# Transformer block: gated linear attention mixer, conv MLP, latent attention

A Trainium2 kernel in Tile, and a series of changes to it. Each change is traced through the code, then its result is given.

The kernel runs one token block of 1024 rows through a GLA-plus-convolution mixer, a convolutional MLP and an eight-head latent attention, with RMS norms and residuals between them. Each fp32 operand of a large product is split into an F32R high part and a low remainder, and `mm3` sums three products in PSUM. In `mixer`, the one-bank PSUM tiles are three "cm" slots for projections and five "g" slots for the GLA heads; per head `front` builds decayed queries and keys, `states` builds masked chunk scores and running states, and `outputs` adds the two contributions in one bank. Many intermediate activations go to DRAM tiles and come back by DMA. Tile gives slots at first writes and places the semaphore waits between engines, while the PE takes its own matmuls in program order.

## The inputs

The reference program's inputs, by name, type and shape:

~~~text
x: float32 [1, 1024, 1024]
norm_mix_pre: float32 [1, 1024]
norm_mix_post: float32 [1, 1024]
norm_ffn_pre: float32 [1, 1024]
norm_ffn_post: float32 [1, 1024]
w_in: float32 [1, 1024, 3104]
conv_a: float32 [1, 3, 512]
gate_up_fwd: float32 [1, 16, 256]
gate_bias_fwd: float32 [1, 256]
gate_up_bwd: float32 [1, 16, 256]
gate_bias_bwd: float32 [1, 256]
gla_head_norm: float32 [1, 128]
w_out: float32 [1, 1024, 1024]
w_up: float32 [1, 1024, 5632]
conv_ffn: float32 [1, 3, 5632]
w_down: float32 [1, 2816, 1024]
l0_norm_2: float32 [1024]
l0_w_in_2: float32 [1024, 1728]
l0_q_norm_2: float32 [384]
l0_w_uq_2: float32 [384, 1536]
l0_kv_norm_2: float32 [256]
l0_w_ukv_2: float32 [256, 2048]
l0_w_out_2: float32 [1024, 1024]
l1_norm_2: float32 [1024]
l1_w_in_2: float32 [1024, 4096]
l1_conv_w_2: float32 [3, 3072]
l1_conv_b_2: float32 [3072]
l1_filt_w1_2: float32 [33, 64]
l1_filt_b1_2: float32 [64]
l1_filt_w2_2: float32 [64, 64]
l1_filt_b2_2: float32 [64]
l1_filt_w3_2: float32 [64, 64]
l1_filt_b3_2: float32 [64]
l1_filt_w4_2: float32 [64, 4096]
l1_filt_freq_2: float32 [64]
l1_filt_bias_2: float32 [2, 1024]
l1_w_out_2: float32 [1024, 1024]
final_norm_2: float32 [1024]
~~~

## The kernel

This version passes the check below.

~~~python
import math
from contextlib import ExitStack
import concourse.bass as bass
import concourse.tile as tile
from concourse import mybir
from concourse.masks import make_identity
from concourse._compat import with_exitstack
F32 = mybir.dt.float32
F32R = mybir.dt.float32r
I32 = mybir.dt.int32
AF = mybir.ActivationFunctionType
ALU = mybir.AluOpType
AX = mybir.AxisListType
PSUM = bass.MemoryType.PSUM
DRAM = bass.MemoryType.DRAM
P = 128
L = 1024
D = 1024
NB = L // P
KT = D // P
D_CONV = 512
GLA_HEADS = 4
DK = 64
DV = 128
CHUNK = 64
NCH = L // CHUNK
D_FF = 2816
FF_T = D_FF // P
EPS = 1e-6
HEADS = 8
NOPE = 128
ROPE = 64
VD = 128
Q_RANK = 384
KV_RANK = 256
QT = Q_RANK // P
KVT = KV_RANK // P
SCALE = (NOPE + ROPE) ** -0.5
OFF_GB, OFF_GC, OFF_GV = 0, 512, 1024
OFF_Q, OFF_K, OFF_V, OFF_GO, OFF_LR = 1536, 1792, 2048, 2560, 3072
UNITS = ((0, 1, 2), (3, 4, 5), (6, 7))
class Block:
    def __init__(self, tc, a):
        self.tc, self.nc, self.a = tc, tc.nc, a
    def pool(self, ctx, name, bufs=1, **kw):
        return ctx.enter_context(self.tc.tile_pool(name=name, bufs=bufs, reuse_waits="tile", **kw))
    def psum(self, name="ps"):
        return self.ps.tile([P, 1024], F32, tag="ps", name=name)
    def bank(self, tag, name):
        return self.ps.tile([P, 512], F32, tag=tag, name=name)
    def split(self, src, hi, lo, scale=None):
        nc = self.nc
        if scale is None:
            nc.scalar.copy(hi, src)
            nc.vector.tensor_tensor(lo, src, hi.bitcast(F32), ALU.subtract)
        else:
            nc.scalar.activation(hi, src, AF.Copy, scale=scale)
            nc.vector.scalar_tensor_tensor(lo, src, scale, hi.bitcast(F32), ALU.mult, ALU.subtract)
    def mm3(self, out, lh, ll, rh, rl, start, stop):
        mm = self.nc.tensor.matmul
        mm(out, lh, rh, start=start, stop=False)
        mm(out, lh, rl, start=False, stop=False)
        mm(out, ll, rh, start=False, stop=stop)
    def rstd(self, ss, n, w=1):
        nc = self.nc
        ms = self.small.tile([P, 8], F32, tag="ms", name="ms")
        nc.vector.tensor_scalar(ms[:, :w], ss, 1.0 / n, EPS, ALU.mult, ALU.add)
        r = self.small.tile([P, 8], F32, tag="rstd", name="rstd")
        nc.gpsimd.tensor_tensor(r[:, :w], ms[:, :w], self.mhalf[:, :w], ALU.pow)
        return r
    def sumsq(self, src, junk):
        ss = self.small.tile([P, 1], F32, tag="ss", name="ss")
        self.nc.scalar.activation(junk, src, AF.Square, accum_out=ss)
        return ss
    def rows(self, *srcs):
        held = []
        def get():
            held.extend(self.row(s) for s in srcs if len(held) < len(srcs))
            return held
        return get
    def row(self, src, tag="grow", bufs=2):
        g = self.pp.tile([P, src.shape[-1]], F32, tag=tag, name="grow", bufs=bufs)
        self.nc.sync.dma_start(g, src.partition_broadcast(P))
        return g
    def weight(self, src, kt, m, view=None, pool=None):
        nc = self.nc
        v = lambda t: t[:, :kt * m].rearrange("p (k m) -> p k m", k=kt)
        raw = v(self.wp.tile([P, 1024], F32, tag="wr", name="wr"))
        if view is None:
            nc.sync.dma_start(raw, src.rearrange("(k p) m -> p k m", p=P))
        else:
            for k in range(kt):
                nc.sync.dma_start(view(raw[:, k]), src[k])
        pool, bufs = (pool, KT) if pool else (self.wp, 3)
        hi = v(pool.tile([P, 1024], F32R, tag="wh", name="wh", bufs=bufs))
        lo = v(pool.tile([P, 1024], F32R, tag="wl", name="wl", bufs=bufs))
        self.split(raw, hi, lo)
        return hi, lo
    def cm_half(self, ps, w, j, m=P):
        for k in range(KT):
            self.mm3(ps[:m], w[0][:, k], w[1][:, k], self.xh[j][:, k], self.xl[j][:, k], k == 0, k == KT - 1)
    def chan_major(self, src, m=P):
        w = self.weight(src, KT, m)
        ps = self.psum("ps_cm")
        for j in range(2):
            self.cm_half(ps[:, j * 512:(j + 1) * 512], w, j, m)
        return ps
    def norm(self, xb, g, hn):
        r = self.rstd(self.sumsq(xb, hn), D)
        self.nc.vector.scalar_tensor_tensor(hn, xb, r[:, :1], g, ALU.mult, ALU.mult)
    def to_x(self, hn, b):
        ps = self.psum("ps_t")
        for k in range(KT):
            self.nc.tensor.transpose(ps[:, k * P:(k + 1) * P], hn[:, k * P:(k + 1) * P], self.ident)
        s = slice((b % 4) * P, (b % 4 + 1) * P)
        self.split(ps.rearrange("p (k t) -> p k t", k=KT), self.xh[b // 4][:, :, s], self.xl[b // 4][:, :, s])
    def drain(self, n=None):
        while self.pending and n != 0:
            self.pending.pop(0)()
            n = None if n is None else n - 1
    def stream(self, ks, fetch, mult, post, name):
        seq = [(u, x) for u in range(len(UNITS)) for x in range(len(ks))]
        ahead = 2
        ops = {f: fetch(UNITS[f[0]], ks[f[1]]) for f in seq[:ahead]}
        at = 0
        for u, unit in enumerate(UNITS):
            x = 0
            while x < len(ks):
                n = ahead if x == 0 else 1
                for f in seq[at + ahead:at + ahead + n]:
                    if f not in ops:
                        ops[f] = fetch(UNITS[f[0]], ks[f[1]])
                if x == 0:
                    self.drain(len(UNITS[u - 1]) if u else 0)
                    ps = [self.psum(name) for _ in unit]
                for i in range(len(unit)):
                    for y in range(x, x + n):
                        mult(ps[i], ops[u, y], i, unit[i], y == 0, y == len(ks) - 1)
                x, at = x + n, at + n
                self.drain(1)
            self.drain()
            steps = [post(b, p_) for b, p_ in zip(unit, ps)]
            self.pending = [f for fs in zip(*steps) for f in fs]
    def outproj(self, act, w, order, post):
        def fetch(unit, k):
            n = len(unit) * P
            raw = self.sp.tile([P, 3 * P], F32, tag="ar", name="ar", bufs=3)[:, :n]
            self.nc.sync.dma_start(raw, act[k * P:(k + 1) * P, unit[0] * P:unit[0] * P + n])
            ah = self.pp.tile([P, 3 * P], F32R, tag="ah", name="ah", bufs=3)
            al = self.pp.tile([P, 3 * P], F32R, tag="al", name="al", bufs=3)
            self.split(raw, ah[:, :n], al[:, :n])
            return (ah, al) + tuple(t[:, 0] for t in w(k))
        def mult(ps, ops, i, b, first, last):
            ah, al, wh, wl = ops
            s = slice(i * P, (i + 1) * P)
            for j in range(2):
                c = slice(j * 512, (j + 1) * 512)
                self.mm3(ps[:, c], ah[:, s], al[:, s], wh[:, c], wl[:, c], first, last)
        self.stream(order, fetch, mult, post, "ps_o")
    def setup(self):
        nc, c, a = self.nc, self.const, self.a
        self.ident = c.tile([P, P], F32, name="ident")
        make_identity(nc, self.ident)
        self.identr = c.tile([P, P], F32R, name="identr")
        nc.vector.tensor_copy(self.identr, self.ident)
        self.mhalf = c.tile([P, 8], F32, name="mhalf")
        nc.vector.memset(self.mhalf, -0.5)
    def columns(self):
        nc, c, a = self.nc, self.const, self.a
        rows = self.pp.tile([P, 2, P], F32, tag="rows", name="rows")
        nc.vector.memset(rows, 0.0)
        nc.sync.dma_start(rows[:88, 0], a["conv_ffn"][0, 0:2].rearrange("w (t p) -> (w t) p", p=P))
        nc.sync.dma_start(rows[88:100, 0], a["conv_a"][0].rearrange("w (t p) -> (w t) p", p=P))
        nc.sync.dma_start(rows[100:104, 0, :DK], a["gate_bias_fwd"].rearrange("o (h p) -> (o h) p", p=DK))
        nc.sync.dma_start(rows[100:104, 0, DK:], a["gate_bias_bwd"].rearrange("o (h p) -> (o h) p", p=DK))
        nc.sync.dma_start(rows[104:105, 0], a["gla_head_norm"])
        nc.sync.dma_start(rows[:44, 1], a["conv_ffn"][0, 2:3].rearrange("w (t p) -> (w t) p", p=P))
        ps = self.psum("ps_cols")
        for i in range(2):
            nc.tensor.transpose(ps[:, i * P:(i + 1) * P], rows[:, i], self.ident)
        cols = c.tile([P, 2 * P], F32, name="cols")
        nc.vector.tensor_copy(cols, ps[:, :2 * P])
        cf = lambda w, t: cols[:, w * 44 + t:w * 44 + t + 1] if w < 2 else cols[:, P + t:P + t + 1]
        self.conv_ffn = cf
        self.conv_a = lambda w, t: cols[:, 88 + w * 4 + t:88 + w * 4 + t + 1]
        self.gate_bias = lambda h: cols[:, 100 + h:101 + h]
        self.head_norm = cols[:, 104:105]
    def mixer_in(self):
        nc, a = self.nc, self.a
        with ExitStack() as ctx:
            pp = self.pp = self.pool(ctx, "p0")
            self.ps = self.pool(ctx, "ps0", bufs=2, space=PSUM)
            xs, hs = {}, {}
            def load(b):
                xs[b] = pp.tile([P, D], F32, tag="xb", name="xb", bufs=4)
                nc.sync.dma_start(xs[b], a["x"][0, b * P:(b + 1) * P])
            def norm(b):
                hs[b] = pp.tile([P, D], F32, tag="hn", name="hn", bufs=2)
                self.norm(xs[b], g, hs[b])
            load(0)
            wv = pp.tile([P, KT, 512], F32, name="wv")
            wvh = pp.tile([P, KT, 512], F32R, name="wvh")
            wvl = pp.tile([P, KT, 512], F32R, name="wvl")
            src = a["w_in"][0].rearrange("(k p) c -> p k c", p=P)[:, :, OFF_V:OFF_V + 512]
            g = self.row(a["norm_mix_pre"][0], bufs=1)
            for k in range(0, KT, 2):
                nc.sync.dma_start(wv[:, k:k + 2], src[:, k:k + 2])
            load(1)
            norm(0)
            self.to_x(hs[0], 0)
            for k in range(KT):
                self.split(wv[:, k], wvh[:, k], wvl[:, k])
            for b in range(NB):
                if b + 2 < NB:
                    load(b + 2)
                if b + 1 < NB:
                    norm(b + 1)
                    self.to_x(hs[b + 1], b + 1)
                ps = self.bank("v", "ps_v")
                s = slice((b % 4) * P, (b % 4 + 1) * P)
                for k in range(KT):
                    self.mm3(ps, self.xh[b // 4][:, k, s], self.xl[b // 4][:, k, s], wvh[:, k], wvl[:, k], k == 0, k == KT - 1)
                nc.scalar.copy(self.vt[:, b], ps)
            self.columns()
    def mixer(self):
        nc, tc, a = self.nc, self.tc, self.a
        w_in = a["w_in"][0]
        vt = self.vt
        with ExitStack() as ctx:
            pp = self.pp = self.pool(ctx, "p1")
            self.ps = self.pool(ctx, "ps1", bufs=3, space=PSUM)
            def gbank(name):
                return self.ps.tile([P, 512], F32, tag="g", name=name, bufs=5)
            def halves(off, m=P):
                w = self.weight(w_in[:, off:off + m], KT, m)
                for j in range(2):
                    ps = self.bank("cm", "ps_cm")
                    self.cm_half(ps, w, j, m)
                    yield j, slice(j * 512, (j + 1) * 512), ps
            lr3 = pp.tile([96, L], F32R, tag="lr3", name="lr3")
            raw = self.wp.tile([P, 1024], F32, tag="wr", name="wr")[:, :KT * 32].rearrange("p (k m) -> p k m", k=KT)
            nc.sync.dma_start(raw, w_in[:, OFF_LR:OFF_LR + 32].rearrange("(k p) m -> p k m", p=P))
            whl = self.wp.tile([P, 1024], F32R, tag="wh", name="wh")[:, :KT * 64].rearrange("p (k m) -> p k m", k=KT)
            self.split(raw, whl[:, :, :32], whl[:, :, 32:])
            for j in range(2):
                c = slice(j * 512, (j + 1) * 512)
                ps = self.bank("cm", "ps_cm")
                for k in range(KT):
                    for x in (self.xh, self.xl):
                        nc.tensor.matmul(ps[:64], whl[:, k], x[j][:, k], start=x is self.xh and k == 0,
                                         stop=x is self.xl and k == KT - 1)
                lr = pp.tile([32, 512], F32, tag="sc", name="lr", bufs=2)
                nc.scalar.copy(lr, ps[32:64])
                nc.vector.tensor_tensor(lr, ps[:32], lr, ALU.add)
                nc.scalar.copy(lr3[0:32, c], lr)
                nc.vector.tensor_tensor(lr3[32:64, c], lr, lr3[0:32, c].bitcast(F32), ALU.subtract)
                nc.scalar.copy(lr3[64:96, c], lr)
            graw = pp.tile([32, 512], F32, tag="sc", name="graw", bufs=2)
            nc.vector.memset(graw, 0.0)
            gv = graw.rearrange("r (h e d) -> r h e d", h=GLA_HEADS, e=2)
            nc.sync.dma_start(gv[0:16, :, 0], a["gate_up_fwd"][0].rearrange("r (h d) -> r h d", h=GLA_HEADS))
            nc.sync.dma_start(gv[16:32, :, 1], a["gate_up_bwd"][0].rearrange("r (h d) -> r h d", h=GLA_HEADS))
            g3 = pp.tile([96, 512], F32R, tag="g3", name="g3")
            nc.scalar.copy(g3[0:32], graw)
            nc.scalar.copy(g3[32:64], graw)
            nc.vector.tensor_tensor(g3[64:96], graw, g3[0:32].bitcast(F32), ALU.subtract)
            ones = pp.tile([P, 2, CHUNK], F32, name="ones")
            nc.gpsimd.memset(ones, 1.0)
            for e, sgn in enumerate((1, -1)):
                for r in (slice(0, 64), slice(64, P)):
                    nc.gpsimd.affine_select(out=ones[r, e], in_=ones[r, e], pattern=[[sgn, CHUNK]], compare_op=ALU.is_ge,
                                            fill=0.0, base=0, channel_multiplier=-sgn)
            mask = pp.tile([P, 2, CHUNK], I32, name="mask")
            nc.vector.tensor_copy(mask, ones)
            smask = pp.tile([P, NCH, CHUNK], F32, name="smask")
            nc.vector.memset(smask, 1.0)
            nc.vector.memset(smask[:64, :, 0:1], 0.0)
            nc.vector.memset(smask[64:, :, CHUNK - 1:CHUNK], 0.0)
            sm = smask.rearrange("p c i -> p (c i)")
            sz = pp.tile([P, 2, 4, CHUNK], F32, name="sz")
            nc.gpsimd.memset(sz, 0.0)
            dd = {}
            def evac(nm, t, off, func, scale=1.0):
                d = dd[nm, t] = self.dram.tile([P, L], F32, name=f"{nm}d{t}")
                for j, c, ps in halves(off + t * P):
                    ev = pp.tile([P, 512], F32, tag="ev", name="ev", bufs=2)
                    nc.scalar.activation(ev, ps, func, scale=scale)
                    nc.sync.dma_start(d[:, c], ev)
            def qk(t):
                evac("q", t, OFF_Q, AF.Copy, DK ** -0.5)
                evac("k", t, OFF_K, AF.Copy)
            def conv(t):
                gc = pp.tile([P, L], F32, tag="cv", name="cv")
                for j, c, ps in halves(OFF_GC + t * P):
                    nc.scalar.copy(gc[:, c], ps)
                for j, c, ps in halves(OFF_GV + t * P):
                    nc.vector.tensor_tensor(gc[:, c], ps, gc[:, c], ALU.mult)
                acc = pp.tile([P, L], F32, tag="ca", name="ca")
                nc.scalar.activation(acc, gc, AF.Copy, scale=self.conv_a(1, t))
                nc.vector.scalar_tensor_tensor(acc[:, 1:], gc[:, :-1], self.conv_a(0, t), acc[:, 1:], ALU.mult, ALU.add)
                nc.vector.scalar_tensor_tensor(acc[:, :-1], gc[:, 1:], self.conv_a(2, t), acc[:, :-1], ALU.mult, ALU.add)
                for j, c, ps in halves(OFF_GB + t * P):
                    ev = pp.tile([P, 512], F32, tag="ev", name="ev", bufs=2)
                    nc.vector.tensor_tensor(ev, ps, acc[:, c], ALU.mult)
                    nc.sync.dma_start(self.y1[t * P:(t + 1) * P, c], ev)
            c3 = lambda t: t.rearrange("p (c i) -> p c i", c=NCH)
            half = [slice(0, 512), slice(512, 1024)]
            def front(h):
                t1 = pp.tile([P, L], F32, tag="t1", name="t1")
                la = pp.tile([P, L], F32, tag="la", name="la")
                for c in half:
                    ps = gbank("ps_g")
                    nc.tensor.matmul(ps, g3[:, h * P:(h + 1) * P], lr3[:, c], start=True, stop=True)
                    nc.scalar.activation(t1[:, c], ps, AF.Abs, bias=self.gate_bias(h))
                    nc.vector.tensor_scalar(la[:, c], ps, self.gate_bias(h), 0.0, ALU.add, ALU.min)
                nc.scalar.activation(t1, t1, AF.Exp, scale=-1.0)
                nc.scalar.activation(t1, t1, AF.Ln, bias=1.0)
                nc.vector.tensor_tensor(la, la, t1, ALU.subtract)
                cum = pp.tile([P, L], F32, tag="t1", name="cum")
                nc.vector.tensor_tensor_scan(cum[:64], sm[:64], la[:64], 0.0, ALU.mult, ALU.add)
                nc.vector.tensor_tensor_scan(cum[64:, ::-1], sm[64:, ::-1], la[64:, ::-1], 0.0, ALU.mult, ALU.add)
                e1 = pp.tile([P, L], F32, tag="e1", name="e1", bufs=2)
                e2 = pp.tile([P, L], F32, tag="e2", name="e2")
                e3 = pp.tile([P, L], F32, tag="la", name="e3")
                dec = self.small.tile([P, NCH], F32, tag="dec", name="dec", bufs=2)
                cc = c3(cum)
                lf, lb = cc[:64, :, CHUNK - 1:CHUNK], cc[64:, :, 0:1]
                iv = 1.0 / 16.0
                nc.vector.tensor_tensor(c3(e3)[:64], lf.to_broadcast([64, NCH, CHUNK]), cc[:64], ALU.subtract)
                nc.vector.tensor_tensor(c3(e3)[64:], lb.to_broadcast([64, NCH, CHUNK]), cc[64:], ALU.subtract)
                nc.scalar.activation(e3, e3, AF.Exp, scale=iv)
                nc.scalar.activation(e2, cum, AF.Exp, scale=-iv)
                nc.scalar.activation(e1, cum, AF.Exp, scale=iv)
                nc.scalar.activation(dec[:64].rearrange("p (c o) -> p c o", o=1), lf, AF.Exp, scale=iv)
                nc.scalar.activation(dec[64:].rearrange("p (c o) -> p c o", o=1), lb, AF.Exp, scale=iv)
                qk2 = []
                r = slice((h % 2) * 64, (h % 2 + 1) * 64)
                for nm in ("q", "k"):
                    t = pp.tile([P, L], F32, tag=nm + "2", name=nm + "2")
                    nc.sync.dma_start(t[:64], dd[nm, h // 2][r])
                    nc.sync.dma_start(t[64:], dd[nm, h // 2][r])
                    qk2.append(t)
                q2, k2 = qk2
                nc.vector.tensor_tensor(e3, e3, k2, ALU.mult)
                nc.vector.tensor_tensor(e2, e2, k2, ALU.mult)
                nc.vector.tensor_tensor(e1, e1, q2, ALU.mult)
                return e1, e2, e3, dec
            def states(h, qin, kin, kout, dec):
                hv = slice(h * DV, (h + 1) * DV)
                kt = pp.tile([P, NB, P], F32, tag="kt", name="kt")
                kv = pp.tile([P, NCH, DV], F32, tag="kv", name="kv")
                kv4 = kv.rearrange("p (b e) d -> p b e d", e=2)
                for g in (0, 1):
                    ps = gbank("ps_kt")
                    for b in range(4):
                        nc.tensor.transpose(ps[:, b * P:(b + 1) * P], kout[:, (g * 4 + b) * P:(g * 4 + b + 1) * P], self.ident)
                    nc.scalar.copy(kt[:, g * 4:g * 4 + 4].rearrange("p b d -> p (b d)"), ps)
                sc = []
                for g in (0, 1):
                    pkv = [gbank("ps_kv") for _ in range(2)]
                    for b in range(4):
                        for e in (0, 1):
                            r = slice(e * 64, (e + 1) * 64)
                            nc.tensor.matmul(pkv[e][:, b * DV:(b + 1) * DV], kt[r, g * 4 + b], vt[r, g * 4 + b, hv], start=True, stop=True)
                    for e in (0, 1):
                        nc.scalar.copy(kv4[:, g * 4:g * 4 + 4, e], pkv[e].rearrange("p (b d) -> p b d", b=4))
                    for e in (0, 1):
                        ps = gbank("ps_s")[:, :4 * CHUNK].rearrange("p (b i) -> p b i", b=4)
                        r = slice(e * 64, (e + 1) * 64)
                        for c in range(8):
                            s = slice((g * 8 + c) * CHUNK, (g * 8 + c + 1) * CHUNK)
                            nc.tensor.matmul(ps[(c % 2) * 64:(c % 2 + 1) * 64, c // 2], kin[r, s], qin[r, s], start=True, stop=True)
                        nc.vector.copy_predicated(sz[:, e], mask[:, e:e + 1].to_broadcast([P, 4, CHUNK]), ps)
                    t = pp.tile([P, 4, CHUNK], F32, tag="sc", name="sc", bufs=2)
                    nc.vector.tensor_tensor(t, sz[:, 0], sz[:, 1], ALU.add)
                    sc.append(t)
                st = pp.tile([P, NCH, DV], F32, tag="st", name="st")
                nc.gpsimd.memset(st[:64, 0], 0.0)
                nc.gpsimd.memset(st[64:, NCH - 1], 0.0)
                for i in range(NCH - 1):
                    for lo, c, n in ((0, i, i + 1), (64, NCH - 1 - i, NCH - 2 - i)):
                        r = slice(lo, lo + 64)
                        nc.vector.scalar_tensor_tensor(st[r, n], st[r, c], dec[r, c:c + 1], kv[r, c], ALU.mult, ALU.add)
                return sc, st
            def outputs(h, qin, sc, st):
                hv = slice(h * DV, (h + 1) * DV)
                on = pp.tile([P, NB, DV], F32, tag="kt", name="on")
                for g in (0, 1):
                    po = gbank("ps_og")
                    for i in range(8):
                        r = slice((i % 2) * 64, (i % 2 + 1) * 64)
                        nc.tensor.matmul(po[r, (i // 2) * DV:(i // 2 + 1) * DV], sc[g][r, i // 2], vt[r, g * 4 + i // 2, hv],
                                         start=i < 2, stop=False, skip_group_check=True)
                    for i in range(8):
                        r, c = slice((i % 2) * 64, (i % 2 + 1) * 64), g * 8 + i
                        nc.tensor.matmul(po[r, (i // 2) * DV:(i // 2 + 1) * DV], qin[:, c * CHUNK:(c + 1) * CHUNK], st[:, c],
                                         start=False, stop=True, skip_group_check=True)
                    o = on[:, g * 4:g * 4 + 4]
                    nc.scalar.activation(o.rearrange("p b d -> p (b d)"), po, AF.Square)
                    ss = self.small.tile([P, 4], F32, tag="ss8", name="ss8", bufs=2)
                    nc.vector.reduce_sum(ss, o, axis=AX.X)
                    r4 = self.rstd(ss, DV, 4)
                    nc.vector.tensor_tensor(o, po.rearrange("p (b d) -> p b d", b=4),
                                            r4[:, :4].rearrange("p (b o) -> p b o", o=1).to_broadcast([P, 4, DV]), ALU.mult)
                for g in (0, 1):
                    ps = gbank("ps_ot")
                    for b in range(4):
                        nc.tensor.transpose(ps[:, b * P:(b + 1) * P], on[:, g * 4 + b], self.ident)
                    c = half[g]
                    sg = pp.tile([P, 512], F32, tag="sg", name="sg", bufs=1)
                    nc.sync.dma_start(sg, dd["go", h][:, c])
                    nc.vector.scalar_tensor_tensor(sg, ps, self.head_norm, sg, ALU.mult, ALU.mult)
                    nc.sync.dma_start(self.y1[D_CONV + h * P:D_CONV + (h + 1) * P, c], sg)
            go = lambda t: evac("go", t, OFF_GO, AF.Silu)
            qk(0)
            f = front(0)
            qk(1)
            go(0)
            go(1)
            go(2)
            go(3)
            for h in range(GLA_HEADS):
                with tc.high_priority():
                    sc, st = states(h, *f)
                    qin = f[0]
                    if h + 1 < GLA_HEADS:
                        f = front(h + 1)
                    outputs(h, qin, sc, st)
                conv(h)
    def residual(self, b, ps, x_in, x_out, rows):
        nc = self.nc
        g_post, g_pre = rows()
        t = self.tp.tile([P, D], F32, tag="t", name="t", bufs=3)
        xr = self.pp.tile([P, D], F32, tag="xr", name="xr", bufs=3)
        def scale():
            nc.sync.dma_start(xr, x_in[b * P:(b + 1) * P])
            r = self.rstd(self.sumsq(ps, t), D)
            nc.vector.scalar_tensor_tensor(t, ps, r[:, :1], g_post, ALU.mult, ALU.mult)
        def add():
            nc.vector.tensor_tensor(xr, t, xr, ALU.add)
            nc.sync.dma_start(x_out[b * P:(b + 1) * P], xr)
            self.norm(xr, g_pre, t)
        return scale, add, lambda: self.to_x(t, b)
    def conv_mlp(self):
        nc, a = self.nc, self.a
        w_up = a["w_up"][0]
        for i in range(FF_T):
            tiles = (i, FF_T + i)
            ws, pss = [], []
            for t in tiles:
                ws.append(self.weight(w_up[:, t * P:(t + 1) * P], KT, P))
                if i:
                    pss.append(self.psum("ps_cm"))
                    for j in range(2):
                        self.cm_half(pss[-1][:, j * 512:(j + 1) * 512], ws[-1], j)
            if not i:
                self.drain(2)
                pss = [self.psum("ps_cm") for _ in tiles]
                for j in range(2):
                    for w, ps in zip(ws, pss):
                        self.cm_half(ps[:, j * 512:(j + 1) * 512], w, j)
                    self.drain()
            acc = []
            for t, ps in zip(tiles, pss):
                y = self.pp.tile([P, L], F32, tag="yc", name="yc", bufs=6)
                nc.scalar.activation(y, ps, AF.Copy, scale=self.conv_ffn(1, t))
                nc.vector.scalar_tensor_tensor(y[:, 1:], ps[:, :-1], self.conv_ffn(0, t), y[:, 1:], ALU.mult, ALU.add)
                nc.vector.scalar_tensor_tensor(y[:, :-1], ps[:, 1:], self.conv_ffn(2, t), y[:, :-1], ALU.mult, ALU.add)
                acc.append(y)
            nc.scalar.activation(acc[0], acc[0], AF.Silu)
            nc.vector.tensor_tensor(acc[1], acc[0], acc[1], ALU.mult)
            nc.sync.dma_start(self.gd[i * P:(i + 1) * P], acc[1])
    def rope(self, x1, x2, o1, o2, cos, sin, tmp):
        tt = self.nc.vector.tensor_tensor
        tt(o1, x1, cos, ALU.mult)
        tt(tmp, x2, sin, ALU.mult)
        tt(o1, o1, tmp, ALU.subtract)
        tt(o2, x1, sin, ALU.mult)
        tt(tmp, x2, cos, ALU.mult)
        tt(o2, o2, tmp, ALU.add)
    def mla_in(self):
        nc, a, pp = self.nc, self.a, self.pp
        w = a["l0_w_in_2"]
        gq = self.row(a["l0_q_norm_2"], tag="gq", bufs=1)
        gkv = self.row(a["l0_kv_norm_2"], tag="gkv", bufs=1)
        cos = pp.tile([P, NB, 32], F32, name="cos")
        sin = pp.tile([P, NB, 32], F32, name="sin")
        nc.sync.dma_start(cos, a["cos"].rearrange("(b p) f -> p b f", p=P))
        nc.sync.dma_start(sin, a["sin"].rearrange("(b p) f -> p b f", p=P))
        ch, cl = self.ch, self.cl
        W = Q_RANK + KV_RANK + ROPE
        NC = QT + KVT
        def post(b, p_):
            kv = p_[:, 512:512 + KV_RANK]
            pe = p_[:, 512 + KV_RANK:512 + KV_RANK + ROPE]
            cn = pp.tile([P, NC * P + P], F32, tag="cn", name="cn", bufs=3)
            def norms():
                r1 = self.rstd(self.sumsq(p_[:, :Q_RANK], cn[:, :Q_RANK]), Q_RANK)
                r2 = self.rstd(self.sumsq(kv, cn[:, Q_RANK:NC * P]), KV_RANK)
                ro = cn[:, NC * P:]
                tmp = pp.tile([P, 32], F32, tag="rt", name="rt", bufs=2)
                self.rope(pe[:, :32], pe[:, 32:], ro[:, :32], ro[:, 32:64], cos[:, b], sin[:, b], tmp)
                nc.vector.tensor_copy(ro[:, 64:], ro[:, :64])
                nc.vector.scalar_tensor_tensor(cn[:, :Q_RANK], p_[:, :Q_RANK], r1[:, :1], gq, ALU.mult, ALU.mult)
                nc.vector.scalar_tensor_tensor(cn[:, Q_RANK:NC * P], kv, r2[:, :1], gkv, ALU.mult, ALU.mult)
            def turn():
                pt = self.psum("ps_ct")
                for k in range(NC + 1):
                    nc.tensor.transpose(pt[:, k * P:(k + 1) * P], cn[:, k * P:(k + 1) * P], self.ident)
                bs = slice(b * P, (b + 1) * P)
                self.split(pt[:, :NC * P].rearrange("p (k t) -> p k t", k=NC), ch[:, :, bs], cl[:, :, bs])
                self.split(pt[:, NC * P:(NC + 1) * P], self.ka[:, bs], self.kb[:, bs])
            return norms, turn
        def mult(ps, ops, i, b, first, last):
            s = slice((b % 4) * P, (b % 4 + 1) * P)
            k, wh, wl = ops
            lh, ll = self.xh[b // 4][:, k, s], self.xl[b // 4][:, k, s]
            self.mm3(ps[:, :Q_RANK], lh, ll, wh[:, 0, :Q_RANK], wl[:, 0, :Q_RANK], first, last)
            self.mm3(ps[:, 512:512 + W - Q_RANK], lh, ll, wh[:, 0, Q_RANK:], wl[:, 0, Q_RANK:], first, last)
        self.stream(list(range(KT)), lambda unit, k: (k,) + self.weight(w[k * P:(k + 1) * P, :W], 1, W), mult, post, "ps_c")
        def gate(t):
            ps = self.chan_major(w[:, W + t * P:W + (t + 1) * P])
            ev = pp.tile([P, L], F32, tag="evg", name="evg", bufs=2)
            nc.scalar.activation(ev, ps, AF.Silu)
            nc.sync.dma_start(self.sgd[t], ev)
        uq = a["l0_w_uq_2"].rearrange("(k p) (h e) -> k p h e", p=P, h=HEADS)
        def q_pe(g, u):
            if u == 0:
                self.wpe = self.weight([uq[k, :, g * 4:g * 4 + 4, NOPE:] for k in range(QT)], QT, 256,
                                       lambda t: t.rearrange("p (h e) -> p h e", h=4))
            wh, wl = self.wpe
            ps = self.psum("ps_tk")
            for i in range(4):
                s = slice((u * 4 + i) * P, (u * 4 + i + 1) * P)
                for k in range(QT):
                    self.mm3(ps[:, i * 256:(i + 1) * 256], ch[:, k, s], cl[:, k, s], wh[:, k], wl[:, k], k == 0, k == QT - 1)
            x = ps.rearrange("p (b h e) -> p b h e", b=4, h=4)
            rp = pp.tile([P, 4, 4, ROPE], F32, tag="rp", name="rp")
            tmp = pp.tile([P, 4, 4, 32], F32, tag="rpt", name="rpt")
            bc = lambda t: t[:, u * 4:u * 4 + 4].rearrange("p b (o f) -> p b o f", o=1).to_broadcast([P, 4, 4, 32])
            self.rope(x[..., :32], x[..., 32:], rp[..., :32], rp[..., 32:], bc(cos), bc(sin), tmp)
            hl = pp.tile([P, 16, 2, ROPE], F32R, tag="hl", name="hl")
            self.split(rp.rearrange("p b h e -> p (b h) e"), hl[:, :, 0], hl[:, :, 1], SCALE)
            def turn(h2):
                pt = self.ps.tile([P, 1024], F32R, tag="ps", name="ps_pt")
                for h in range(2):
                    for i in range(4):
                        nc.tensor.transpose(pt[:, (h * 4 + i) * P:(h * 4 + i + 1) * P],
                                            hl[:, i * 4 + h2 * 2 + h].rearrange("p e d -> p (e d)"), self.identr)
                ev = pp.tile([P, 1024], F32, tag="evg", name="evp", bufs=2)
                nc.scalar.copy(ev, pt.bitcast(F32))
                for h in range(2):
                    nc.sync.dma_start(self.qpd[g * 4 + h2 * 2 + h][:, u * 512:(u + 1) * 512], ev[:, h * 512:(h + 1) * 512])
            return [lambda: turn(0), lambda: turn(1)]
        gate(0)
        self.drain(2)
        gate(1)
        self.drain()
        for i in range(4):
            self.pending = q_pe(i // 2, i % 2)
            gate(2 + i)
            self.drain()
        gate(6)
        gate(7)
    def attention(self):
        nc, pp, a = self.nc, self.pp, self.a
        heads, scores, units, vs = {}, {}, {}, {}
        wuq, wukv = a["l0_w_uq_2"], a["l0_w_ukv_2"]
        ukv = wukv.rearrange("(k p) (h e) -> k p h e", p=P, h=HEADS)
        ch, cl = self.ch, self.cl
        def prepare(h, alloc):
            q = [pp.tile([P, 2, 512], F32R, tag="q", name="q", bufs=3) for _ in range(2)]
            k = pp.tile([P, 2, L], F32R, tag="k", name="k", bufs=2)
            qp = pp.tile([P, L], F32R, tag="qp", name="qp", bufs=2)
            nc.gpsimd.dma_start(qp, self.qpd[h])
            if h % 2 == 0:
                for x in range(2):
                    vs[h + x] = pp.tile([P, 2, NB, VD], F32R, tag="v", name="v", bufs=3)
            heads[h] = q, k, qp, vs[h], [None, None]
            w = {}
            def proj(nm, src, k0, kn, j, scale, out):
                if j == 0:
                    w[nm] = self.weight(src, kn, P)
                ps = alloc()
                for x in range(kn):
                    c = slice(j * 512, (j + 1) * 512)
                    self.mm3(ps, w[nm][0][:, x], w[nm][1][:, x], ch[:, k0 + x, c], cl[:, k0 + x, c], x == 0, x == kn - 1)
                self.split(ps, out[:, 0], out[:, 1], scale)
            def values(u):
                if u == 0:
                    w["v"] = self.weight([ukv[x, :, h:h + 2, NOPE:] for x in range(KVT)], KVT, 256,
                                         lambda t: t.rearrange("p (h e) -> p h e", h=2))
                ps = alloc()
                for i in range(2):
                    s = slice((u * 2 + i) * P, (u * 2 + i + 1) * P)
                    for x in range(KVT):
                        self.mm3(ps[:, i * 256:(i + 1) * 256], ch[:, QT + x, s], cl[:, QT + x, s], w["v"][0][:, x], w["v"][1][:, x],
                                 x == 0, x == KVT - 1)
                p4 = ps.rearrange("p (b h e) -> p h b e", b=2, h=2)
                for x in range(2):
                    self.split(p4[:, x], vs[h + x][:, 0, u * 2:u * 2 + 2], vs[h + x][:, 1, u * 2:u * 2 + 2])
            wq = wuq[:, h * (NOPE + ROPE):h * (NOPE + ROPE) + NOPE]
            wk = wukv[:, h * (NOPE + VD):h * (NOPE + VD) + NOPE]
            kc = lambda j: k[:, :, j * 512:(j + 1) * 512]
            steps = [lambda: proj("k", wk, QT, KVT, 0, None, kc(0)), lambda: proj("k", wk, QT, KVT, 1, None, kc(1)),
                     lambda: proj("q", wq, 0, QT, 0, SCALE, q[0]), lambda: proj("q", wq, 0, QT, 1, SCALE, q[1])]
            if h % 2 == 0:
                steps += [lambda u=u: values(u) for u in range(4)]
            return steps
        def score(g):
            h, b = divmod(g, NB)
            q, k, qp = heads[h][:3]
            q, s, sl = q[b // 4], slice(b * P, (b + 1) * P), slice((b % 4) * P, (b % 4 + 1) * P)
            ps = self.psum("ps_s")
            for j in range(2):
                c = slice(j * 512, (j + 1) * 512)
                nc.tensor.matmul(ps[:, c], q[:, 0, sl], k[:, 0, c], start=True, stop=False)
                nc.tensor.matmul(ps[:, c], q[:, 0, sl], k[:, 1, c], start=False, stop=False)
                nc.tensor.matmul(ps[:, c], q[:, 1, sl], k[:, 0, c], start=False, stop=False)
                nc.tensor.matmul(ps[:, c], qp[:, s], self.ka[:, c], start=False, stop=False)
                nc.tensor.matmul(ps[:, c], qp[:, s], self.kb[:, c], start=False, stop=True)
            nm = self.small.tile([P, 1], F32, tag="nm", name="nm")
            nc.vector.reduce_max(nm, ps, axis=AX.X, negate=True)
            e = pp.tile([P, L], F32, tag="e", name="e", bufs=3)
            sm = self.small.tile([P, 1], F32, tag="sm", name="sm")
            nc.scalar.activation(e, ps, AF.Exp, bias=nm, accum_out=sm)
            rs = self.small.tile([P, 1], F32, tag="rs", name="rs")
            nc.vector.reciprocal(rs, sm)
            nc.gpsimd.tensor_scalar(e, e, rs, 1.0, ALU.mult, ALU.mult)
            scores[g] = e
        def probs(g):
            e = scores.pop(g)
            u, i = divmod(g, 2)
            if i == 0:
                units[u] = (pp.tile([P, NB, 256], F32R, tag="pth", name="pth", bufs=3),
                            pp.tile([P, NB, 256], F32R, tag="ptl", name="ptl", bufs=2))
            pt = self.psum("ps_pt")
            for kt in range(NB):
                nc.tensor.transpose(pt[:, kt * P:(kt + 1) * P], e[:, kt * P:(kt + 1) * P], self.ident)
            s = slice(i * P, (i + 1) * P)
            self.split(pt.rearrange("p (k t) -> p k t", k=NB), units[u][0][:, :, s], units[u][1][:, :, s])
        def values(u):
            h, w = divmod(u, 4)
            v, sg = heads[h][3:]
            j = w // 2
            c = slice(j * 512, (j + 1) * 512)
            if w % 2 == 0:
                heads[h, "po"] = self.ps.tile([P, 512], F32, tag="po", name="po", bufs=1)
                sg[j] = pp.tile([P, 512], F32, tag="sg", name="sg", bufs=2)
                nc.sync.dma_start(sg[j], self.sgd[h][:, c])
            po = heads[h, "po"]
            pth, ptl = units.pop(u)
            for kt in range(NB):
                self.mm3(po[:, (w % 2) * 256:(w % 2 + 1) * 256], v[:, 0, kt], v[:, 1, kt], pth[:, kt], ptl[:, kt],
                         kt == 0, kt == NB - 1)
            if w % 2:
                nc.vector.tensor_tensor(sg[j], po, sg[j], ALU.mult)
                nc.sync.dma_start(self.y2[h * P:(h + 1) * P, c], sg[j])
        def spread(h):
            st = prepare(h, lambda: self.ps.tile([P, 512], F32, tag="pj", name="ps_pj", bufs=1))
            k0, k1, q0, q1 = st[:4]
            v = st[4:] or [None] * 4
            return [k0, k1, q0, v[0], q1, v[1], v[2], v[3]]
        for f in prepare(0, lambda: self.psum("ps_pj")[:, :512]):
            f()
        n = HEADS * NB
        score(0)
        score(1)
        for g in range(n):
            h, b = divmod(g, NB)
            if b == 0:
                steps = spread(h + 1) if h + 1 < HEADS else [None] * NB
            if g + 2 < n:
                score(g + 2)
            probs(g)
            if g % 2 == 0 and g >= 2:
                values(g // 2 - 1)
            if steps[b]:
                steps[b]()
        values(n // 2 - 1)
    def final(self, b, ps, g):
        nc = self.nc
        def post():
            xr = self.pp.tile([P, D], F32, tag="xr", name="xr", bufs=3)
            nc.sync.dma_start(xr, self.x2[b * P:(b + 1) * P])
            nc.vector.tensor_tensor(xr, ps, xr, ALU.add)
            t = self.pp.tile([P, D], F32, tag="t", name="t", bufs=2)
            self.norm(xr, g, t)
            nc.sync.dma_start(self.a["out"][0, b * P:(b + 1) * P], t)
        return (post,)
    def run(self):
        a = self.a
        self.pending = []
        with ExitStack() as top:
            self.const = self.pool(top, "const")
            self.small = self.pool(top, "small", bufs=4)
            self.wp = self.pool(top, "wp", bufs=3)
            self.dram = top.enter_context(self.tc.tile_pool(name="dram", bufs=1, space=DRAM))
            dt = lambda shape, name: self.dram.tile(shape, F32, name=name)
            self.y1, self.y2 = dt([D, L], "y1"), dt([D, L], "y2")
            self.x1, self.x2 = dt([L, D], "x1"), dt([L, D], "x2")
            self.gd = dt([D_FF, L], "gd")
            self.sgd = [dt([P, L], f"sgd{h}") for h in range(HEADS)]
            self.qpd = [dt([P, L], f"qpd{h}") for h in range(HEADS)]
            self.setup()
            xs = ExitStack()
            xp = self.pool(xs, "xp", side="right")
            self.xh = [xp.tile([P, KT, 512], F32R, name=f"xh{j}") for j in range(2)]
            self.xl = [xp.tile([P, KT, 512], F32R, name=f"xl{j}") for j in range(2)]
            self.sp = self.pool(xs, "sp", side="right")
            with ExitStack() as s1:
                self.vt = self.pool(s1, "vt").tile([P, NB, 512], F32, name="vt")
                self.mixer_in()
                self.mixer()
            psa = ExitStack()
            self.ps = self.pool(psa, "psA", bufs=4, space=PSUM)
            self.tp = self.pool(xs, "tp", side="right")
            with ExitStack() as s1:
                self.pp = self.pool(s1, "p3")
                g12 = self.rows(a["norm_mix_post"][0], a["norm_ffn_pre"][0])
                self.outproj(self.y1, lambda k: self.weight(a["w_out"][0, k * P:(k + 1) * P], 1, D), [4, 5, 6, 7, 0, 1, 2, 3],
                             lambda b, ps: self.residual(b, ps, a["x"][0], self.x1, g12))
                self.drain(2)
                self.conv_mlp()
                g34 = self.rows(a["norm_ffn_post"][0], a["l0_norm_2"])
                self.outproj(self.gd, lambda k: self.weight(a["w_down"][0, k * P:(k + 1) * P], 1, D), list(range(FF_T)),
                             lambda b, ps: self.residual(b, ps, self.x1, self.x2, g34))
                self.drain(2)
                self.drain(2)
            with ExitStack() as s0:
                cp = self.pool(s0, "cp")
                self.ka = cp.tile([P, L], F32R, name="ka")
                self.kb = cp.tile([P, L], F32R, name="kb")
                self.ch = cp.tile([P, QT + KVT, L], F32R, name="ch")
                self.cl = cp.tile([P, QT + KVT, L], F32R, name="cl")
                with ExitStack() as s1:
                    self.pp = self.pool(s1, "p7")
                    self.mla_in()
                psa.close()
                xs.close()
                with ExitStack() as s1:
                    self.pp = self.pool(s1, "p8")
                    self.ps = self.pool(s1, "psB", bufs=3, space=PSUM)
                    self.attention()
            with ExitStack() as s1:
                self.sp = self.pool(s1, "sp9")
                self.pp = self.pool(s1, "p9")
                self.ps = self.pool(s1, "psC", bufs=4, space=PSUM)
                gf = self.rows(a["final_norm_2"])
                wo = {}
                def w_out(k):
                    if k not in wo:
                        wo[k] = self.weight(a["l0_w_out_2"][k * P:(k + 1) * P], 1, D, pool=self.pp)
                    return wo[k]
                self.outproj(self.y2, w_out, list(range(KT)), lambda b, ps: self.final(b, ps, gf()[0]))
                self.drain()
def block_kernel(tc, *args):
    Block(tc, dict(zip(_INS + ["cos", "sin", "out"], args))).run()
_INS = ["x", "norm_mix_pre", "norm_mix_post", "norm_ffn_pre", "norm_ffn_post", "w_in", "conv_a", "gate_up_fwd",
        "gate_bias_fwd", "gate_up_bwd", "gate_bias_bwd", "gla_head_norm", "w_out", "w_up", "conv_ffn", "w_down",
        "l0_norm_2", "l0_w_in_2", "l0_q_norm_2", "l0_w_uq_2", "l0_kv_norm_2", "l0_w_ukv_2", "l0_w_out_2", "final_norm_2"]
_OUTS = [((1, 1024, 1024), "float32")]
def kernel(**inputs):
    import numpy as _np
    import concourse.bacc as _bacc
    import concourse.tile as _tile
    from concourse import mybir as _mybir
    from concourse.bass_utils import run_bass_kernel_spmd as _run
    nc = _bacc.Bacc("TRN2", target_bir_lowering=False, num_devices=1)
    arrays, args = {}, []
    def given(name, a):
        arrays[name] = a
        args.append(nc.dram_tensor(name, a.shape, _mybir.dt.from_np(a.dtype), kind="ExternalInput").ap())
    for name in _INS:
        given(f"in_{name}_dram", _np.ascontiguousarray(inputs[name]))
    inv = 1.0 / (_np.float32(10000.0) ** (_np.arange(0, ROPE, 2, dtype=_np.float32) / _np.float32(ROPE)))
    ang = (_np.arange(L, dtype=_np.float32)[:, None] * inv[None, :].astype(_np.float32)).astype(_np.float32)
    given("cos_dram", _np.cos(ang).astype(_np.float32))
    given("sin_dram", _np.sin(ang).astype(_np.float32))
    for i, (shape, dtype) in enumerate(_OUTS):
        dt = _mybir.dt.from_np(_np.dtype(dtype))
        args.append(nc.dram_tensor(f"out_{i}_dram", shape, dt, kind="ExternalOutput").ap())
    with _tile.TileContext(nc) as tc:
        block_kernel(tc, *args)
    r = _run(nc, [arrays], core_ids=[0])
    got = tuple(r.results[0][f"out_{i}_dram"] for i in range(len(_OUTS)))
    return got[0]
~~~

## The check

Each version is built for the chip and then run in the instruction-level simulator with its race detector on. The run must end, and the outputs must be finite and agree with the reference within bounds. A version can fail by a data race (a PSUM bank conflict among them), a semaphore race, a deadlock, NaN or inf, wrong values, a read of memory that it has not written, or a refusal by the build. The simulator fills memory that was never written with NaN and refuses most reads of bytes that still belong to an earlier tile. Tile gives a tile its slot at its first write; tiles of one tag take their slots in the order in which the code first writes them, while other ready work may be reordered; a deadlock over slots is found when the kernel is built.

## Change 1, to the kernel above

~~~diff
--- before.py
+++ after.py
@@ -264,21 +264,26 @@
             nc.scalar.copy(g3[0:32], graw)
             nc.scalar.copy(g3[32:64], graw)
             nc.vector.tensor_tensor(g3[64:96], graw, g3[0:32].bitcast(F32), ALU.subtract)
-            ones = pp.tile([P, 2, CHUNK], F32, name="ones")
-            nc.gpsimd.memset(ones, 1.0)
-            for e, sgn in enumerate((1, -1)):
-                for r in (slice(0, 64), slice(64, P)):
-                    nc.gpsimd.affine_select(out=ones[r, e], in_=ones[r, e], pattern=[[sgn, CHUNK]], compare_op=ALU.is_ge,
-                                            fill=0.0, base=0, channel_multiplier=-sgn)
-            mask = pp.tile([P, 2, CHUNK], I32, name="mask")
-            nc.vector.tensor_copy(mask, ones)
+            masks = []
+            for sgn, (r0, c0) in ((1, (0, 64)), (-1, (64, 0))):
+                m = pp.tile([P, P], F32, tag="ones", name="maskf")
+                nc.gpsimd.memset(m, 1.0)
+                nc.gpsimd.affine_select(out=m, in_=m, pattern=[[sgn, P]], compare_op=ALU.is_ge,
+                                        fill=0.0, base=0, channel_multiplier=-sgn)
+                nc.vector.memset(m[r0:r0 + 64, c0:c0 + 64], 0.0)
+                mi = pp.tile([P, P], I32, name=f"mask{sgn}")
+                nc.vector.tensor_copy(mi, m)
+                masks.append(mi)
             smask = pp.tile([P, NCH, CHUNK], F32, name="smask")
             nc.vector.memset(smask, 1.0)
             nc.vector.memset(smask[:64, :, 0:1], 0.0)
             nc.vector.memset(smask[64:, :, CHUNK - 1:CHUNK], 0.0)
             sm = smask.rearrange("p c i -> p (c i)")
-            sz = pp.tile([P, 2, 4, CHUNK], F32, name="sz")
-            nc.gpsimd.memset(sz, 0.0)
+            sz = []
+            for i in range(2):
+                t = pp.tile([P, 512], F32, name=f"sz{i}")
+                nc.gpsimd.memset(t, 0.0)
+                sz.append(t)
             dd = {}
             def evac(nm, t, off, func, scale=1.0):
                 d = dd[nm, t] = self.dram.tile([P, L], F32, name=f"{nm}d{t}")
@@ -357,22 +362,23 @@
                     nc.scalar.copy(kt[:, g * 4:g * 4 + 4].rearrange("p b d -> p (b d)"), ps)
                 sc = []
                 for g in (0, 1):
-                    pkv = [gbank("ps_kv") for _ in range(2)]
-                    for b in range(4):
-                        for e in (0, 1):
-                            r = slice(e * 64, (e + 1) * 64)
-                            nc.tensor.matmul(pkv[e][:, b * DV:(b + 1) * DV], kt[r, g * 4 + b], vt[r, g * 4 + b, hv], start=True, stop=True)
                     for e in (0, 1):
-                        nc.scalar.copy(kv4[:, g * 4:g * 4 + 4, e], pkv[e].rearrange("p (b d) -> p b d", b=4))
+                        ps = gbank("ps_kv")
+                        r = slice(e * 64, (e + 1) * 64)
+                        for b in range(4):
+                            nc.tensor.matmul(ps[:, b * DV:(b + 1) * DV], kt[r, g * 4 + b], vt[r, g * 4 + b, hv], start=True, stop=True)
+                        nc.scalar.copy(kv4[:, g * 4:g * 4 + 4, e], ps.rearrange("p (b d) -> p b d", b=4))
                     for e in (0, 1):
-                        ps = gbank("ps_s")[:, :4 * CHUNK].rearrange("p (b i) -> p b i", b=4)
-                        r = slice(e * 64, (e + 1) * 64)
-                        for c in range(8):
-                            s = slice((g * 8 + c) * CHUNK, (g * 8 + c + 1) * CHUNK)
-                            nc.tensor.matmul(ps[(c % 2) * 64:(c % 2 + 1) * 64, c // 2], kin[r, s], qin[r, s], start=True, stop=True)
-                        nc.vector.copy_predicated(sz[:, e], mask[:, e:e + 1].to_broadcast([P, 4, CHUNK]), ps)
-                    t = pp.tile([P, 4, CHUNK], F32, tag="sc", name="sc", bufs=2)
-                    nc.vector.tensor_tensor(t, sz[:, 0], sz[:, 1], ALU.add)
+                        ps = gbank("ps_s")
+                        r = slice(e * 64, e * 64 + 64)
+                        for b in range(4):
+                            s = slice((g * 4 + b) * P, (g * 4 + b + 1) * P)
+                            nc.tensor.matmul(ps[:, b * P:(b + 1) * P], kin[r, s], qin[r, s], start=True, stop=True)
+                        nc.vector.copy_predicated(sz[e].rearrange("p (b i) -> p b i", b=4),
+                                                  masks[e].rearrange("p (o i) -> p o i", o=1).to_broadcast([P, 4, P]),
+                                                  ps.rearrange("p (b i) -> p b i", b=4))
+                    t = pp.tile([P, 512], F32, tag="sc", name="sc", bufs=2)
+                    nc.vector.tensor_tensor(t, sz[0], sz[1], ALU.add)
                     sc.append(t)
                 st = pp.tile([P, NCH, DV], F32, tag="st", name="st")
                 nc.gpsimd.memset(st[:64, 0], 0.0)
@@ -387,10 +393,9 @@
                 on = pp.tile([P, NB, DV], F32, tag="kt", name="on")
                 for g in (0, 1):
                     po = gbank("ps_og")
-                    for i in range(8):
-                        r = slice((i % 2) * 64, (i % 2 + 1) * 64)
-                        nc.tensor.matmul(po[r, (i // 2) * DV:(i // 2 + 1) * DV], sc[g][r, i // 2], vt[r, g * 4 + i // 2, hv],
-                                         start=i < 2, stop=False, skip_group_check=True)
+                    for b in range(4):
+                        nc.tensor.matmul(po[:, b * DV:(b + 1) * DV], sc[g][:, b * P:(b + 1) * P], vt[:, g * 4 + b, hv],
+                                         start=b == 0, stop=False, skip_group_check=True)
                     for i in range(8):
                         r, c = slice((i % 2) * 64, (i % 2 + 1) * 64), g * 8 + i
                         nc.tensor.matmul(po[r, (i // 2) * DV:(i // 2 + 1) * DV], qin[:, c * CHUNK:(c + 1) * CHUNK], st[:, c],
~~~

The change computes GLA scores as 128x128 two-chunk blocks with two block masks and two sz tiles, sums values per whole block, and fills the ps_kv banks one chunk half at a time. Two things are to be checked: whether masks and the zeros kept in sz confine t to within-chunk entries in each direction, and whether start=b == 0 alone makes every po column block begin from its own product.

`affine_select` keeps `m[p, i]` where sgn * (i - p) >= 0, with p the key row and i the query column of a 128-position block. For sgn = 1 that leaves i >= p, and the memset of rows 0:64, columns 64:128 clears the one cross-chunk square left. For sgn = -1 it leaves i <= p, and rows 64:128, columns 0:64 are cleared. Each `m` is copied to its own `mi` before the next takes the "ones" slot. `sz[0]` and `sz[1]` are zeroed once, and `copy_predicated` later writes only mask positions, so `t` is zero across chunks. Each e has its own "ps_s" tile, so the two row halves do not write one bank without an evacuation between them.

The b == 0 matmul writes `po[:, 0:128]` on all 128 partitions. The Trainium skill (PSUM — Partial Sum Buffer) says its start clears the written-bits of the whole 2 KiB bank in every quadrant written, and that matmuls complete in program order. Blocks 1 to 3 therefore overwrite columns 128:512 and set their bits, and the eight state matmuls add. The other chunk's 64 keys meet zeros in `t`.

Verdict: it passes the check.

Result: the version passed the check.

## Change 2, on top of change 1

~~~diff
--- before.py
+++ after.py
@@ -238,23 +238,10 @@
                     self.cm_half(ps, w, j, m)
                     yield j, slice(j * 512, (j + 1) * 512), ps
             lr3 = pp.tile([96, L], F32R, tag="lr3", name="lr3")
-            raw = self.wp.tile([P, 1024], F32, tag="wr", name="wr")[:, :KT * 32].rearrange("p (k m) -> p k m", k=KT)
-            nc.sync.dma_start(raw, w_in[:, OFF_LR:OFF_LR + 32].rearrange("(k p) m -> p k m", p=P))
-            whl = self.wp.tile([P, 1024], F32R, tag="wh", name="wh")[:, :KT * 64].rearrange("p (k m) -> p k m", k=KT)
-            self.split(raw, whl[:, :, :32], whl[:, :, 32:])
-            for j in range(2):
-                c = slice(j * 512, (j + 1) * 512)
-                ps = self.bank("cm", "ps_cm")
-                for k in range(KT):
-                    for x in (self.xh, self.xl):
-                        nc.tensor.matmul(ps[:64], whl[:, k], x[j][:, k], start=x is self.xh and k == 0,
-                                         stop=x is self.xl and k == KT - 1)
-                lr = pp.tile([32, 512], F32, tag="sc", name="lr", bufs=2)
-                nc.scalar.copy(lr, ps[32:64])
-                nc.vector.tensor_tensor(lr, ps[:32], lr, ALU.add)
-                nc.scalar.copy(lr3[0:32, c], lr)
-                nc.vector.tensor_tensor(lr3[32:64, c], lr, lr3[0:32, c].bitcast(F32), ALU.subtract)
-                nc.scalar.copy(lr3[64:96, c], lr)
+            for j, c, ps in halves(OFF_LR, 32):
+                nc.scalar.copy(lr3[0:32, c], ps[:32])
+                nc.vector.tensor_tensor(lr3[32:64, c], ps[:32], lr3[0:32, c].bitcast(F32), ALU.subtract)
+                nc.scalar.copy(lr3[64:96, c], ps[:32])
             graw = pp.tile([32, 512], F32, tag="sc", name="graw", bufs=2)
             nc.vector.memset(graw, 0.0)
             gv = graw.rearrange("r (h e d) -> r h e d", h=GLA_HEADS, e=2)
~~~

The change drops the packed whl low-rank projection and its lr copy, and builds lr3 straight from the PSUM halves that halves(OFF_LR, 32) yields. Two things are to be checked: whether the three row groups of lr3 still hold the high, low and high parts that g3 pairs with, and whether weight and cm_half with m=32 write all of ps[:32] that the three reads use.

`nc.scalar.copy(lr3[0:32, c], ps[:32])` rounds the PSUM values to F32R, and the same copy into `lr3[64:96, c]` gives the same high part. The subtraction into `lr3[32:64, c]` takes `ps[:32]` minus rows 0:32, which is the low part. `g3` holds the high part of `graw` in rows 0:32 and 32:64 and its remainder in rows 64:96. Contracting the 96 rows gives high·high, high·low and low·high, the intended three terms.

`weight(w_in[:, off:off + m], KT, m)` with m = 32 uses 8 * 32 = 256 of the 1024 columns in each of `raw`, `hi` and `lo`, and fills all of them. `cm_half` writes `ps[:m]`: 24 matmuls, each with 32 stationary columns and 512 moving columns, so every output covers 32 partitions by 512 columns. Only the first has start set and only the last has stop set. All of `ps[:32]` is thus written and summed, and rows 32:128, which stay unwritten, are named by none of the three reads. The generator yields after the last matmul, so the reads depend on the complete sum.

Verdict: it passes the check.

Result: the version passed the check.

## Change 3, to the kernel above

~~~diff
--- before.py
+++ after.py
@@ -238,23 +238,10 @@
                     self.cm_half(ps, w, j, m)
                     yield j, slice(j * 512, (j + 1) * 512), ps
             lr3 = pp.tile([96, L], F32R, tag="lr3", name="lr3")
-            raw = self.wp.tile([P, 1024], F32, tag="wr", name="wr")[:, :KT * 32].rearrange("p (k m) -> p k m", k=KT)
-            nc.sync.dma_start(raw, w_in[:, OFF_LR:OFF_LR + 32].rearrange("(k p) m -> p k m", p=P))
-            whl = self.wp.tile([P, 1024], F32R, tag="wh", name="wh")[:, :KT * 64].rearrange("p (k m) -> p k m", k=KT)
-            self.split(raw, whl[:, :, :32], whl[:, :, 32:])
-            for j in range(2):
-                c = slice(j * 512, (j + 1) * 512)
-                ps = self.bank("cm", "ps_cm")
-                for k in range(KT):
-                    for x in (self.xh, self.xl):
-                        nc.tensor.matmul(ps[:64], whl[:, k], x[j][:, k], start=x is self.xh and k == 0,
-                                         stop=x is self.xl and k == KT - 1)
-                lr = pp.tile([32, 512], F32, tag="sc", name="lr", bufs=2)
-                nc.scalar.copy(lr, ps[32:64])
-                nc.vector.tensor_tensor(lr, ps[:32], lr, ALU.add)
-                nc.scalar.copy(lr3[0:32, c], lr)
-                nc.vector.tensor_tensor(lr3[32:64, c], lr, lr3[0:32, c].bitcast(F32), ALU.subtract)
-                nc.scalar.copy(lr3[64:96, c], lr)
+            for j, c, ps in halves(OFF_LR, 32):
+                nc.scalar.copy(lr3[0:32, c], ps[:32])
+                nc.vector.tensor_tensor(lr3[32:64, c], ps[:32], lr3[0:32, c].bitcast(F32), ALU.subtract)
+                nc.scalar.copy(lr3[64:96, c], ps[:32])
             graw = pp.tile([32, 512], F32, tag="sc", name="graw", bufs=2)
             nc.vector.memset(graw, 0.0)
             gv = graw.rearrange("r (h e d) -> r h e d", h=GLA_HEADS, e=2)
~~~

The change replaces the packed whl projection and the lr staging tiles with halves(OFF_LR, 32), whose PSUM output is split directly into lr3. Two things are to be checked: whether the three mm3 products over 32 columns give the low-rank values in ps[:32] accurately enough, and whether the "sc", "wr", "wh", "wl" and "cm" slots still rotate without a wait that cannot be met.

`weight` splits the 32 columns into `hi` and the remainder `lo`, and `mm3` adds hi·xh, hi·xl and lo·xh over KT = 8 steps, 24 matmuls into `ps[:32]`. The packed code also formed lo·xl. That product multiplies two rounding remainders, so it is second order in the F32R rounding error, while every first-order term is kept. The later product of `g3` with `lr3` likewise keeps three of four terms. `ps[:32]` therefore already holds, up to that term, the value that `lr` used to assemble from two row groups.

`weight` takes one of three slots each in "wr", "wh" and "wl". `raw` is freed by the two split instructions, `hi` and `lo` by the 48 matmuls of both halves, which read them with `xh` and `xl` from `mixer_in`. Each half takes one of three "cm" slots and is freed by its three reads, which write `lr3` and wait for nothing later. "sc" now begins with `graw`, freed by the three `g3` instructions; each head's two `t` tiles are freed by matmuls in `outputs`, written before the next head's `states`. Every wait points to earlier code.

Verdict: it passes the check.

Result: the version passed the check.

## Change 4, to the kernel above

~~~diff
--- before.py
+++ after.py
@@ -364,13 +364,13 @@
                             nc.tensor.matmul(pkv[e][:, b * DV:(b + 1) * DV], kt[r, g * 4 + b], vt[r, g * 4 + b, hv], start=True, stop=True)
                     for e in (0, 1):
                         nc.scalar.copy(kv4[:, g * 4:g * 4 + 4, e], pkv[e].rearrange("p (b d) -> p b d", b=4))
+                    ps = gbank("ps_s").rearrange("p (e b i) -> p e b i", e=2, b=4)
                     for e in (0, 1):
-                        ps = gbank("ps_s")[:, :4 * CHUNK].rearrange("p (b i) -> p b i", b=4)
                         r = slice(e * 64, (e + 1) * 64)
                         for c in range(8):
                             s = slice((g * 8 + c) * CHUNK, (g * 8 + c + 1) * CHUNK)
-                            nc.tensor.matmul(ps[(c % 2) * 64:(c % 2 + 1) * 64, c // 2], kin[r, s], qin[r, s], start=True, stop=True)
-                        nc.vector.copy_predicated(sz[:, e], mask[:, e:e + 1].to_broadcast([P, 4, CHUNK]), ps)
+                            nc.tensor.matmul(ps[(c % 2) * 64:(c % 2 + 1) * 64, e, c // 2], kin[r, s], qin[r, s], start=True, stop=True)
+                    nc.vector.copy_predicated(sz, mask.rearrange("p e (o i) -> p e o i", o=1).to_broadcast([P, 2, 4, CHUNK]), ps)
                     t = pp.tile([P, 4, CHUNK], F32, tag="sc", name="sc", bufs=2)
                     nc.vector.tensor_tensor(t, sz[:, 0], sz[:, 1], ALU.add)
                     sc.append(t)
~~~

The change puts both directions' scores in one ps_s bank with an e axis and masks them into sz with a single copy_predicated. Two things are to be checked: whether matmuls from the two row halves r may write the same partitions of one ps bank without colliding or disturbing each other's results, and whether the broadcast mask, sz and ps agree element for element.

`gbank("ps_s")` is 512 fp32 columns, one 2 KiB bank, and both passes over e now write it. With e = 0 the stationary operand `kin[r, s]` lies on partitions 0:64, with e = 1 on 64:128: two row tiles of the PE array, each 64 by 64. The e = 0 pass ends with c = 6 into rows 0:64 and c = 7 into rows 64:128. The next matmul, e = 1 with c = 0, goes to rows 0:64 again, the quadrants that c = 6 writes.

Only the c = 7 matmul stands between those two, and the sole reader, `copy_predicated`, comes after the loop. No other engine touches the bank there, so PE has nothing to wait for. The Trainium skill (PSUM — Partial Sum Buffer) says different row tiles may not access one bank at the same time, and that such writes to one bank and quadrant raise a collision. Disjoint columns do not help.

The mask view, `sz` and `ps` are all [128, 2, 4, 64] with e, block and column in one order, so the second place agrees. The unordered row tiles still make a PSUM race.

Verdict: it fails with a data race.

Result: the version failed with a data race.

~~~text
PsumBankConflict: PSUM bank conflict (core 0): PE WRITE(ps_s_1178) and the earlier PE WRITE(ps_s_1178) both use PSUM bank 7, partitions 0-31, and nothing orders them: the earlier instruction is PE instruction #473 and engine PE is only synchronized with PE instructions through #453. PSUM collision: two Tensor Engine matmuls from different row tiles (stationary operands at SBUF partitions 0 and 64, tiling mode 64x64) write the same PSUM bank quadrant (partitions 0-63 and 0-63) without ordering. The PE array runs different row tiles of one tiling mode concurrently; on trn2 this is NRT error 1004 (PSUM_COLLISION) at 4 or more fp32 columns per matmul and silently wrong sums at 1-2 columns. Order the two with a semaphore wait, or put them on different banks. (neuron-cc's scheduler fences such pairs, in a pass concourse does not run; Tile serializes the accesses to each PSUM bank.)
[cut]
~~~
